# A change to a kernel

A Trainium2 kernel in raw Bass. Each change is traced through the code before it is run; then its result is given, and at the end why.

## The inputs

From the reference program:

~~~python
D_MODEL = 1024
BATCH = 1
SEQ = 256
DEPTH = 2
N_HEADS_A = 8
HEAD_DIM_A = 64
KV_LATENT = 256
IDX_HEADS = 8
IDX_DIM = 64
TOPK_MAX = 256
Q_BLOCK = 128
SSM_D_INNER = 1024
SSM_HEADS = 16
SSM_HEAD_DIM = SSM_D_INNER // SSM_HEADS
SSM_GROUPS = 2
SSM_STATE = 128
SSM_CONV = 4
SSM_CHUNK = 128
SC_WIDTH = D_MODEL
SC_CONV = 3
D_FF = -(-8 * D_MODEL // (3 * 256)) * 256
EPS = 1e-6
A_SIZES = (N_HEADS_A * HEAD_DIM_A, KV_LATENT, IDX_HEADS * IDX_DIM, IDX_DIM, IDX_HEADS)
B_SIZES = (SSM_D_INNER, SSM_D_INNER + 2 * SSM_GROUPS * SSM_STATE, SSM_HEADS)
D_IN_EVEN = sum(A_SIZES) + sum(B_SIZES)
D_OUT_EVEN = N_HEADS_A * HEAD_DIM_A + SSM_D_INNER
DEPTH_2 = 1
HEAD_DIM = 64
FOX_HEADS = 8
SWA_HEADS = 8
SWA_KV_HEADS = 2
SWA_GROUP = SWA_HEADS // SWA_KV_HEADS
WINDOW = 128
ROPE_THETA = 10000.0
N_GROUPS = 8
EXPERTS_PER_GROUP = 8
N_EXPERTS = N_GROUPS * EXPERTS_PER_GROUP
TOP_K = 2
D_EXPERT = D_MODEL // 2
MOE_BLOCK = 128
FOX_W = FOX_HEADS * HEAD_DIM
N_IN = sum(IN_SPLITS)
def setup_inputs(seed=0):
    out = dict(first_inputs(seed))
    for name, value in second_inputs(seed + 1).items():
        if name != "x":
            out[name + "_2"] = value
    return out
def setup_inputs(seed=0):
    import zlib
    import numpy as np
    out = dict(_drawn_inputs(seed))
    spreads = {}
    factors = {'l0_kv_norm': 5.283,
     'l1_ffn_norm': 3.944,
     'b_gate_2': 8.0,
     'attn_sinks_2': 5.156,
     'b_group_2': 8.0,
     'b_expert_2': 7.894,
     'l0_conv_b': 2.671,
     'l0_ssm_norm': 3.369}
    for name, (base, spread) in spreads.items():
        noise = np.random.default_rng([zlib.crc32(name.encode()), seed]).standard_normal(out[name].shape)
        drawn = base * np.exp(spread * noise) if base else spread * noise
        out[name] = __import__('jax').numpy.asarray(drawn.astype(out[name].dtype))
    for name, factor in factors.items():
        out[name] = (out[name] * factor).astype(out[name].dtype)
    return out
~~~

## The kernel

This version passes the check below. Parts that the changes do not touch are left out, as marked.

~~~python
from contextlib import ExitStack
import numpy as np
import concourse.bass as bass
from concourse import mybir
F32 = mybir.dt.float32
F32R = mybir.dt.float32r
I32 = mybir.dt.int32
ALU = mybir.AluOpType
ACT = mybir.ActivationFunctionType
AX_X = mybir.AxisListType.X
P = 128
T = 256
NT = T // P
D = 1024
KD = D // P
# ... lines 16 to 27 left out
D_FF = 2816
NF = D_FF // P
N_GROUPS = 8
PER_GROUP = 8
N_EXPERTS = 64
D_EXPERT = 512
NE = D_EXPERT // P
CAP = 128
SLOTS = 6
# ... lines 37 to 42 stand in the diff
ARENA = 18176
STAT = 1056
LOG1P = [1 / (2 * k + 1) for k in range(8, 0, -1)]
UNITS = [(0, 0, (0, 2, 4, 6), P), (0, 4, (1, 3, 5, 7), P),
         (1, 8, (0, 2), T), (1, 10, (1, 3), T), (1, 12, (4, 6), T), (1, 14, (5, 7), T)]
# ... lines 48 to 60 left out
class PsumOrder:
    def __init__(self, tile_ready, act_drained, dve_drained):
        self.tile_ready = tile_ready
        self.sem = {"act": act_drained, "dve": dve_drained}
        self.at, self.info, self.count = {}, [], {"act": 0, "dve": 0}
        self.n = 0
    def add(self, name, drainer):
        assert name not in self.at, name
        self.at[name] = len(self.info)
        self.n += 1
        self.count[drainer] += 1
        self.info.append((name, drainer, self.n, self.count[drainer]))
    def skip(self):
        self.info.append(None)
    def bank(self, name):
        return self.at[name] % 8
    def ready(self, name):
        return self.tile_ready, self.info[self.at[name]][2]
    def drained(self, name):
        _, drainer, _, k = self.info[self.at[name]]
        return self.sem[drainer], k
    def bank_free(self, name):
        before = self.at[name] - 8
        if before < 0 or self.info[before] is None:
            return None
        return self.drained(self.info[before][0])
class WeightRing:
    def __init__(self, landed):
        self.landed_sem = landed
        self.next = 0
        self.dmas = [0] * SLOTS
        self.last = [None] * SLOTS
        self.unit = {}
    def add(self, name, n_dma, release, slot=None):
        if slot is None:
            slot, self.next = self.next % SLOTS, self.next + 1
        before = self.last[slot]
        self.dmas[slot] += n_dma
        self.unit[name] = (slot, before, 16 * self.dmas[slot])
        self.last[slot] = release
        return slot
    def slot(self, name):
        return self.unit[name][0]
    def landed(self, name):
        slot, _, value = self.unit[name]
# ... lines 106 to 111 stand in the diff
    def __call__(self, ins):
        self.base = self.base + 1
        ins.then_inc(self.sem, 1)
        self.eng.wait_ge(self.sem, self.base)
def program(nc, d, out):
    with ExitStack() as ctx:
        def sb(name, shape, dt=F32):
            return ctx.enter_context(nc.sbuf_tensor(name, shape, dt))
        def sem(name):
            return ctx.enter_context(nc.semaphore(name))
# ... lines 122 to 125 left out
        xn = sb("xn", [P, NT, D])
# ... lines 127 to 129 left out
        with ExitStack() as float32_names:
            ring, xnT, arena = [float32_names.enter_context(nc.sbuf_tensor(name, shape, F32)) for name, shape in (
                ("ring", [P, SLOTS, SLOT]), ("xnT", [P, KD, T]), ("arena", [P, ARENA]))]
        ring_r = [sb(f"ring_r{i}", [P, SLOT], F32R) for i in range(SLOTS)]
        xnT_r, arena_r = sb("xnT_r", [P, KD, T], F32R), sb("arena_r", [P, ARENA], F32R)
# ... lines 135 to 143 left out
        arena_at, stat_at = [0], [0]
        def carve(*shape, of=arena):
            v = part(of, arena_at[0], shape)
            arena_at[0] += int(np.prod(shape))
            return v
# ... lines 149 to 152 left out
        def c(name, a=None, b=None):
            at, width = AT[name]
            a, b = (0, width) if a is None else (a, a + 1 if b is None else b)
            return small[:, at + a:at + b]
# ... lines 157 to 161 left out
        ss, mean, rstd = few(8, NT), few(8, NT), few(8, NT)
# ... lines 163 to 168 left out
        mixT = carve(12, T)
# ... lines 170 to 183 left out
        iw, dt_in, dt, a_dt = few(NT, 8), few(NT, 16), few(NT, 16), few(NT, 16)
        neg_A = few(16)
        acs, acs_exp, end_exp = few(3, 16), few(16), few(16)
        top8 = few(NT, 8)
        sp = few(7, NT * 16)
# ... lines 189 to 199 stand in the diff
        fox_d = carve(2, 512)
        gates = carve(2, KD, T)
        mergedT = xn[:, :, :].rearrange("p a b -> p (a b)").rearrange("p (k t) -> p k t", k=KD)
        stat_mark = stat_at[0]
        stat_at[0] = 240
# ... lines 205 to 209 left out
        arena_at[0] = 0
# ... lines 211 to 230 left out
        psum = ctx.enter_context(nc.psum_tensor("psum", [P, 8, 512], F32))
        small_in, x_in, row_in, router_in = sem("small_in"), sem("x_in"), sem("row_in"), sem("router_in")
        landed = [sem(f"landed{i}") for i in range(SLOTS)]
        tile_ready, act_drained, dve_drained = sem("tile_ready"), sem("act_drained"), sem("dve_drained")
        act_step, dve_step, pool_step = sem("act_step"), sem("dve_step"), sem("pool_step")
        squares, rstd_ready, xn_ready = sem("squares"), sem("rstd_ready"), sem("xn_ready")
        part_used = sem("part_used")
        kv_sq, kv_rstd, ckv_ready = sem("kv_sq"), sem("kv_rstd"), sem("ckv_ready")
        pads_zero = sem("pads_zero")
        logits_masked, probs_raw, sums_inverted, probs_ready = (
            sem("logits_masked"), sem("probs_raw"), sem("sums_inverted"), sem("probs_ready"))
        conv_sum, conv_done = sem("conv_sum"), sem("conv_done")
        il_used, ssm_y, end_sub = sem("il_used"), sem("ssm_y"), sem("end_sub")
        sp_abs, sp_exp, a_ready, a_log_exp = sem("sp_abs"), sem("sp_exp"), sem("a_ready"), sem("a_log_exp")
        xdt_ready, decays_ready = sem("xdt_ready"), sem("decays_ready")
        seg_ready, seg_exp, ssm_w = sem("seg_ready"), sem("seg_exp"), sem("ssm_w")
        state_ready, y_sq, y_rstd, y_ready = sem("state_ready"), sem("y_sq"), sem("y_rstd"), sem("y_ready")
        f_abs, f_exp, log_f_ready = sem("f_abs"), sem("f_exp"), sem("log_f_ready")
        angles, sincos, roped = sem("angles"), sem("sincos"), sem("roped")
# ... lines 250 to 255 stand in the diff
        x_rows, m_sel, m_xg, m_xg_hi, m_xg_lo = sem("x_rows"), sem("m_sel"), sem("m_xg"), sem("m_xg_hi"), sem("m_xg_lo")
        m_small, m_selT, m_gate = sem("m_small"), sem("m_selT"), sem("m_gate")
        m_hi, m_lo, m_unit, m_silu, m_h = sem("m_hi"), sem("m_lo"), sem("m_unit"), sem("m_silu"), sem("m_h")
        m_turned, m_hT_hi, m_hT_lo = sem("m_turned"), sem("m_hT_hi"), sem("m_hT_lo")
# ... lines 260 to 269 stand in the diff
                    before(u)
                    O.add(f"{kind}_l{u}", "dve")
                if 1 <= u <= len(UNITS):
                    O.add(f"{kind}_t{u - 1}", "act")
                if u >= 2:
                    O.add(f"{kind}_o{u - 2}", "dve")
        def plan_out(name):
            for tc, h in RES:
# ... lines 278 to 352 left out
        W = WeightRing(landed)
        for n, last in (("iq", "iq1"), ("misc", "misc1"), ("q", "q1"), ("xb0", "xb1"), ("xb1", "xb3"), ("xb2", "xb5"),
                        ("z0", "z10"), ("z1", "z11")):
            W.add(n, 1, O.ready(last))
        W.add("kv", 2, O.ready("v1"))
        parts = [0]
        def part_release():
            parts[0] += 1
            return part_used, parts[0]
        def plan_rows(name, n, tiles):
# ... lines 363 to 380 stand in the diff
            W.add(n, 1, O.ready(last))
        plan_rows("out2", 2, "out2")
        MOE = []
        for e in range(PER_GROUP):
            MOE += [("w1", e), ("w3", e)] + ([("w2", e - 1)] if e else [])
        MOE.append(("w2", PER_GROUP - 1))
        assert len(MOE) == 3 * PER_GROUP and len(MOE) % SLOTS == 0
        MOE_SLOT = [(W.next + u) % SLOTS for u in range(len(MOE))]
# ... lines 389 to 392 left out
        def slot8(s, n=512):
            return ring[:, s, 0:KD * n].rearrange("p (k n) -> p k n", k=KD)
        def bank(name):
            return psum[:, O.bank(name), :]
# ... lines 397 to 402 stand in the diff
            cc, hq = i // 4, i % 4
            return O.ready(f"y{cc}{hq // 2}") if hq % 2 else (ssm_y, 2 * cc + hq // 2 + 1)
        NORMS = {0: 0, 1: 1, 2: 2, 3: 3, "first": 4, 4: 5, 5: 6, "last": 7}
        GAIN = ["attn_norm", "ffn_norm", "l1_norm", "ffn1_norm", "attn2_norm", "moe_norm"]
# ... lines 407 to 409 left out
        def hi_lo_passes(x_hi, x_lo, u_hi, u_lo):
            return ((x_hi, u_hi), (x_hi, u_lo), (x_lo, u_hi))
        PREFETCH = MOE[:SLOTS]
        @block.sync
        def _(sp):
# ... lines 415 to 418 left out
            def load(name, *pieces):
                if W.vacated(name):
                    sp.wait_ge(*W.vacated(name))
                for dst, src in pieces:
                    sp.dma_start(dst, src).then_inc(landed[W.slot(name)], 16)
# ... lines 424 to 428 left out
            def ffn(n, gate, up, down):
# ... lines 430 to 476 left out
            def expert_load(kind, e, u):
                slot = MOE_SLOT[u]
                if kind == "w2":
                    dst, src = unit_rows_at(slot), d["w2"][bass.ds(e * NE, NE)].rearrange("k p n -> p k n")
                else:
                    dst, src = ring[:, slot, :], d[kind][bass.ds(e, 1)].rearrange("a p n -> p (a n)")
# ... lines 483 to 516 left out
        def _(pe):
            mm = nc.tensor.matmul
            seen = [0]
            def begin(name):
                if O.bank_free(name):
                    pe.wait_ge(*O.bank_free(name))
            def end(name, ins):
                seen[0] += 1
                assert O.ready(name)[1] == seen[0], name
                ins.then_inc(tile_ready, 1)
            def norm_T(n):
                pe.wait_ge(xn_ready, NT * (n + 1))
                for j in range(4):
                    name = f"norm{n}_{j}"
                    begin(name)
                    for kk in range(2):
                        for tc in range(NT):
                            at = kk * T + tc * P
# ... lines 535 to 541 stand in the diff
                begin(name)
                for m in range(count):
                    for k in range(KD):
                        last = mm(bank(name)[:, m * T:(m + 1) * T], w[:, k, (first + m) * P:(first + m + 1) * P],
                                  xnT[:, k, :], start=(k == 0), stop=(k == KD - 1))
                end(name, last)
            def tokens(name, unit, tc, width, n=512):
                w = slot8(W.slot(unit), n)
# ... lines 550 to 554 left out
            def out_rows(name, src, n):
                for tc, h in RES:
                    begin(f"{name}_{tc}{h}")
                for kc in range(4 * n):
                    unit = f"{name}w{kc // 4}"
                    if kc % 4 == 0:
                        pe.wait_ge(*W.landed(unit))
                    for tc, h in RES:
                        last = mm(bank(f"{name}_{tc}{h}"), src[:, kc, tc * P:(tc + 1) * P],
                                  unit_rows(unit)[:, kc % 4, h * 512:(h + 1) * 512],
# ... lines 565 to 570 stand in the diff
                K = KINDS[kind] * NU
                def logits(u):
                    tc, _, heads, w = UNITS[u]
                    name = f"{kind}_l{u}"
                    begin(name)
                    for i, h in enumerate(heads):
# ... lines 577 to 588 left out
                def mix(u):
                    tc, _, heads, w = UNITS[u]
                    name = f"{kind}_o{u}"
                    pe.wait_ge(*O.drained(f"{kind}_t{u}"))
# ... lines 593 to 609 left out
            def ffn(n):
                norm_T(2 * n + 1)
                normed(2 * n + 1)
                base = O.at[f"ffn{n}_11"] + 1
                gu = [psum[:, (base + b) % 8, :] for b in range(2)]
# ... lines 615 to 648 stand in the diff
                pe.wait_ge(ffn_h, (n + 1) * NF)
                down(NF - 1, s[(NF - 1) % FFN_RING], stop=True)
            pe.wait_ge(small_in, 32)
            norm_T(0)
            normed(0)
            pe.wait_ge(*W.landed("iq"))
            for j in range(2):
                channels(f"iq{j}", "iq", 2 * j)
            pe.wait_ge(*W.landed("misc"))
# ... lines 658 to 666 left out
            for name in ("iq0", "iq1", "ik"):
                pe.wait_ge(*O.drained(name))
# ... lines 669 to 676 left out
            pe.wait_ge(*W.landed("q"))
# ... lines 678 to 768 left out
            pe.wait_ge(*O.drained("B_tok"))
# ... lines 770 to 784 left out
            for j in range(4):
                name = f"yT{j}"
                begin(name)
                for kk in range(2):
                    for tc in range(NT):
                        at = kk * T + tc * P
                        last = nc.tensor.transpose(bank(name)[:, at:at + P],
                                                   y_tok[:, tc, (2 * j + kk) * P:(2 * j + kk + 1) * P], ident)
                end(name, last)
            for j in (2, 3):
                pe.wait_ge(*O.drained(f"yT{j}"))
            out_rows("out0", mixT, 3)
            ffn(0)
# ... lines 798 to 817 stand in the diff
            for n in ("fq", "fk"):
                pe.wait_ge(*W.landed(n))
                for j in range(2):
                    channels(f"{n}{j}", n, 2 * j)
            pe.wait_ge(*W.landed("fv"))
            for tc in range(NT):
                tokens(f"fv{tc}", "fv", tc, 512)
            pe.wait_ge(*W.landed("misc2"))
            for tc in range(NT):
                tokens(f"misc2_{tc}", "misc2", tc, 264, 264)
            pe.wait_ge(*W.landed("sq"))
            for tc in range(NT):
                tokens(f"sq{tc}", "sq", tc, 512)
            for n in ("gf", "gs"):
                for j in range(4):
                    if j % 2 == 0:
                        pe.wait_ge(*W.landed(f"{n}{j // 2}"))
# ... lines 835 to 840 left out
            def forget_sums(u):
                tc, _, heads, wd = UNITS[u]
# ... lines 843 to 914 left out
            def expert_in(u, n):
                kind, e = MOE[u]
                pe.wait_ge(m_lo, n * NM + (u + 1))
                dst = psum[:, (H1_BANK if kind == "w1" else H3_BANK)[e % 2], :]
                u_hi, u_lo = w_hi[:, u % HI_SLOTS, :], ring_r[MOE_SLOT[u]]
# ... lines 920 to 925 left out
            def expert_out(u, n, halfway=lambda: None):
# ... lines 927 to 929 left out
                u_hi, u_lo = w_hi[:, u % HI_SLOTS, :], ring_r[MOE_SLOT[u]]
# ... lines 931 to 940 left out
            def gather(n):
                pe.wait_ge(m_sel, n + 1)
                for k in range(KD):
                    dst = psum[:, XG_BANK[k // 4], (k % 4) * CAP:(k % 4 + 1) * CAP]
# ... lines 945 to 988 left out
        def _(act):
            A = nc.scalar.activation
            def square(n, source):
                for tc in range(NT):
                    act.wait_ge(*source(tc))
                    A(xn[:, tc, :], x[:, tc, :], ACT.Square, accum_out=ss[:, NORMS[n], tc:tc + 1]).then_inc(squares, 1)
            def added(name):
                return lambda tc: O.drained(f"{name}_{tc}1")
            def norm_T(n):
                for j in (0, 2):
                    act.wait_ge(*O.ready(f"norm{n}_{j}"))
                    for kk in range(2):
# ... lines 1001 to 1006 stand in the diff
                if len(dst.shape) == 3:
                    src = src.rearrange("p (a b) -> p a b", a=dst.shape[1])
                A(dst, src, func).then_inc(act_drained, 1)
            def attention(kind):
                K = KINDS[kind]
                def probs(u):
# ... lines 1013 to 1015 left out
                    if u >= 2:
                        act.wait_ge(*O.ready(f"{kind}_t{u - 2}"))
# ... lines 1018 to 1022 left out
                    if kind == "swa":
                        act.wait_ge(sink_sub, u + 1)
                        A(sink_e[:, at:at + nh], sink_d[:, at:at + nh], ACT.Exp).then_inc(sink_exp, 1)
                for u in range(NU + 1):
                    if u < NU:
                        probs(u)
# ... lines 1029 to 1040 stand in the diff
            act.wait_ge(*O.ready("iq0"))
            copy("iq0", iqT[:, 0:2, :])
            copy("ik", ikT, T)
            for tc in range(NT):
                act.wait_ge(*O.drained(f"misc{tc}"))
                A(work[:, tc, :], ckv[:, tc, :], ACT.Square, accum_out=ss_kv[:, tc, :]).then_inc(kv_sq, 1)
# ... lines 1047 to 1053 left out
            A(sp[:, 1, :], sp[:, 0, :], ACT.Exp, scale=-1.0).then_inc(sp_exp, 1)
            A(neg_A, c("A_log"), ACT.Exp).then_inc(a_log_exp, 1)
# ... lines 1056 to 1062 left out
            for j in range(6):
                if j >= 2:
                    act.wait_ge(conv_sum, j - 1)
                act.wait_ge(*O.ready(f"xb{j}"))
                A(xp[:, j % 2, :, 3:259], bank2(f"xb{j}"), ACT.Copy).then_inc(act_drained, 1)
# ... lines 1068 to 1087 left out
            A(end_exp, sp[:, 2, 0:16], ACT.Exp).then_inc(decays_ready, 1)
            A(acs_exp, acs[:, 1, :], ACT.Exp).then_inc(decays_ready, 1)
            def seg(i):
                act.wait_ge(*O.drained(f"bc{i // 4}{i % 4}"))
                if i >= 2:
                    act.wait_ge(ssm_w, i - 1)
                A(pr[:, i % 2, :], lm[:, i % 2, :], ACT.Exp).then_inc(seg_exp, 1)
# ... lines 1095 to 1100 left out
            for i in range(4):
                cc, g = i // 2, i % 2
                act.wait_ge(y_gated, i + 1)
                A(xs[:, cc, g * 512:(g + 1) * 512], y_tok[:, cc, g * 512:(g + 1) * 512], ACT.Square,
                  accum_out=ssg[:, cc, g:g + 1]).then_inc(y_sq, 1)
            for j in (0, 2):
                act.wait_ge(*O.ready(f"yT{j}"))
                for kk in range(2):
# ... lines 1109 to 1119 stand in the diff
            norm_T(4)
            copy("fq0", qT[:, 0:2, :])
            copy("fk0", kT[:, 0:2, :])
            for tc in range(NT):
                copy(f"fv{tc}", v_tok[:, tc, :])
            for tc in range(NT):
                act.wait_ge(*O.ready(f"misc2_{tc}"))
                A(f_in[:, tc, :], bank(f"misc2_{tc}")[:, 0:8], ACT.Copy)
                A(rope_x[:, tc, 512:640], bank(f"misc2_{tc}")[:, 8:136], ACT.Copy)
                A(sv[:, tc, :], bank(f"misc2_{tc}")[:, 136:264], ACT.Copy).then_inc(act_drained, 1)
            act.wait_ge(f_abs, 1)
            A(f_u, f_tmp[:, 0, :], ACT.Exp, scale=-1.0).then_inc(f_exp, 1)
# ... lines 1132 to 1134 left out
            A(sin_t[:, :, :], red[:, :, :], ACT.Sin).then_inc(sincos, 1)
            A(cos_t[:, :, :], cosr[:, :, :], ACT.Sin).then_inc(sincos, 1)
            for gi, n in enumerate(("gf", "gs")):
                for j in range(4):
                    act.wait_ge(*O.ready(f"{n}{j}"))
# ... lines 1140 to 1175 left out
            with act.Fori(0, passes) as p:
# ... lines 1177 to 1179 left out
                with act.Fori(0, N_GROUPS) as g:
                    n = act.snap(p * N_GROUPS + g)
                    for u, (kind, e) in enumerate(MOE):
# ... lines 1183 to 1192 left out
                        if kind == "w1":
                            act.wait_ge(m_unit, n * NM + (u + 1))
                            A(h_e[:, e % 2, :], psum[:, H1_BANK[e % 2], :], ACT.Silu).then_inc(m_silu, 1)
# ... lines 1196 to 1200 left out
                    for i in range(2):
                        A(y_hi[:, i * 512:(i + 1) * 512], psum[:, Y_BANK[i], :], ACT.Copy).then_inc(m_y_hi, 1)
# ... lines 1203 to 1207 left out
        def _(dve):
            V = nc.vector
            step = Steps(dve, dve_step)
            def drain(name, ins):
                ins.then_inc(dve_drained, 1)
                dve.wait_ge(*O.drained(name))
            def norm(n):
                for tc in range(NT):
                    dve.wait_ge(rstd_ready, NT * NORMS[n] + tc + 1)
                    V.tensor_scalar(xn[:, tc, :], x[:, tc, :], rstd[:, NORMS[n], tc:tc + 1], None,
                                    ALU.mult).then_inc(xn_ready, 1)
                for j in (1, 3):
                    dve.wait_ge(*O.ready(f"norm{n}_{j}"))
                    for kk in range(2):
                        k = 2 * j + kk
# ... lines 1223 to 1228 stand in the diff
                    dve.wait_ge(rstd_ready, NT * NORMS[n] + tc + 1)
                    V.scalar_tensor_tensor(x[:, tc, :], x[:, tc, :], rstd[:, NORMS[n], tc:tc + 1], norm_row[:, :],
                                           ALU.mult, ALU.mult).then_inc(done, 1)
                    dve.wait_ge(done, tc + 1)
            def add_out(name):
                for tc, h in RES:
                    tile = f"{name}_{tc}{h}"
                    dve.wait_ge(*O.ready(tile))
                    part_x = x[:, tc, h * 512:(h + 1) * 512]
                    drain(tile, V.tensor_tensor(part_x, part_x, bank(tile), ALU.add))
            def copy(name, dst):
                dve.wait_ge(*O.ready(name))
# ... lines 1241 to 1243 left out
                drain(name, V.tensor_copy(dst, src))
# ... lines 1245 to 1255 left out
            def attention(kind, mask_of, dst):
                K = KINDS[kind]
                def masked(u):
# ... lines 1259 to 1272 left out
                    dve.wait_ge(*O.ready(name))
                    dst_l = lm[:, u % 2, :].rearrange("p (a b) -> p a b", a=nh)
                    drain(name, V.scalar_tensor_tensor(dst_l, bank(name).rearrange("p (a b) -> p a b", a=nh), DH ** -0.5,
# ... lines 1276 to 1281 left out
                    if kind == "swa":
                        V.tensor_tensor(sink_d[:, col:col + nh], sinks, m, ALU.subtract).then_inc(sink_sub, 1)
# ... lines 1284 to 1292 left out
                def mixed(u):
                    tc, _, heads, w = UNITS[u]
                    nh, a = len(heads), DH * (heads[0] % 2)
                    name = f"{kind}_o{u}"
                    dve.wait_ge(*O.ready(name))
                    out_u = dst[a:a + DH, heads[0] // 2:heads[0] // 2 + nh, tc * P:(tc + 1) * P]
                    src = bank(name)[a:a + DH, 0:nh * P].rearrange("p (a b) -> p a b", a=nh)
                    drain(name, V.tensor_copy(out_u, src))
                for u in range(NU + 2):
                    if u < NU:
                        masked(u)
                    if 1 <= u <= NU:
                        invert(u - 1)
# ... lines 1306 to 1319 stand in the diff
            copy("iq1", iqT[:, 2:4, :])
            for tc in range(NT):
                name = f"misc{tc}"
                dve.wait_ge(*O.ready(name))
                step(V.tensor_scalar(iw[:, tc, :], bank(name)[:, 256:264], DH ** -0.5 * HEADS ** -0.5, None, ALU.mult))
                step(V.tensor_tensor(dt_in[:, tc, :], bank(name)[:, 264:280], c("dt_bias"), ALU.add))
                drain(name, V.tensor_copy(ckv[:, tc, :], bank(name)[:, 0:256]))
# ... lines 1327 to 1332 left out
            for u, (tc, _, heads, w) in enumerate(UNITS):
                dve.wait_ge(*O.drained(f"il{u}"))
# ... lines 1335 to 1390 left out
            def gather(cc, g):
# ... lines 1392 to 1395 left out
                drain(f"y{cc}{g}", V.tensor_tensor(y, bank(f"y{cc}{g}"), xs[:, cc, cols], ALU.add))
                if cc == 1:
                    dve.wait_ge(*O.ready(f"yo{g}"))
                    t = y_part[:, 0, :]
                    dve.wait_ge(decays_ready, 2)
                    drain(f"yo{g}", V.tensor_tensor(t.rearrange("p (a b) -> p a b", a=8),
# ... lines 1402 to 1422 left out
            for j in (1, 3):
                dve.wait_ge(*O.ready(f"yT{j}"))
                for kk in range(2):
                    k = 2 * j + kk
# ... lines 1427 to 1439 stand in the diff
                step(V.tensor_scalar(sc_conv[:, b, :], cv[:, b, 2:T + 2], c("sc_w", 2 * KD + j), None, ALU.mult))
                for tap in (1, 0):
# ... lines 1442 to 1450 stand in the diff
            for tc in range(NT):
                step(V.tensor_scalar(ang[:, tc, :], c("freq"), pos_f[:, tc:tc + 1], None, ALU.mult))
            step(V.tensor_scalar(rope_k[:, :, :], ang[:, :, :], 1 / (2 * np.pi), ROUND, ALU.mult, ALU.add))
            step(V.tensor_scalar(rope_k[:, :, :], rope_k[:, :, :], ROUND, None, ALU.subtract))
# ... lines 1455 to 1461 left out
            dve.wait_ge(*O.drained("misc2_1"))
# ... lines 1463 to 1471 left out
            dve.wait_ge(*O.ready("fox_c"))
            drain("fox_c", V.tensor_copy(fox_c[:, :, :], bank("fox_c")[:, 0:16].rearrange("p (a b) -> p a b", a=NT)))
            attention("fox", lambda tc: causal_mask[tc], mixT[:, 0:4, :])
            attention("swa", lambda tc: window_mask[tc], mixT[:, 4:8, :])
            for j in range(4):
                for gi, n in enumerate(("pf", "ps")):
                    dve.wait_ge(*O.ready(f"{n}{j}"))
                    drain(f"{n}{j}", V.tensor_tensor(lm[:, gi, :].rearrange("p (a b) -> p a b", a=2), bank2(f"{n}{j}"),
# ... lines 1480 to 1599 left out
        def _(pool):
# ... lines 1601 to 1605 left out
            def norm(n):
                for tc in range(NT):
                    r = NORMS[n]
                    pool.wait_ge(squares, NT * r + tc + 1)
                    inverse_root(ss[:, r, tc:tc + 1], mean[:, r, tc:tc + 1], rstd[:, r, tc:tc + 1], D, rstd_ready)
# ... lines 1611 to 1687 left out
def layout(i):
# ... lines 1689 to 1694 left out
    q, kk = np.arange(P)[:, None], np.arange(P)[None, :]
# ... lines 1696 to 1715 left out
    for name, (at, width) in AT.items():
# ... lines 1717 to 1754 left out
~~~

## The check

Each version is built for the chip and then run in the instruction-level simulator with its race detector on. The run must end, and the outputs must be finite and agree with the reference within bounds. A version can fail by a data race, a semaphore race, a deadlock, NaN or inf, wrong values, a read of memory that it has not written, or a refusal by the build. The simulator fills memory that was never written with NaN and refuses most reads of bytes that still belong to an earlier tile.

## Change 1, to the kernel above

~~~diff
--- before.py
+++ after.py
@@ -37,6 +37,7 @@
 SLOT = 4096
 HI_SLOTS = 3
 FFN_RING = 4
+FFN_WORDS = 3072
 PI = 3.1415925
 TWO_PI = (6.28125, 0.0019350051879882812, 3.019915981956753e-07)
 ROUND = 12582912.0
@@ -106,6 +107,25 @@
         return self.landed_sem[slot], value
     def vacated(self, name):
         return self.unit[name][1]
+class SplitOrder:
+    def __init__(self, high, low):
+        self.high_sem, self.low_sem = high, low
+        self.unit = {}
+    def add(self, name, at, words, release):
+        before = [r for a, w, r in self.places() if a < at + words and at < a + w]
+        self.unit[name] = (len(self.unit) + 1, at, words, release, before)
+    def places(self):
+        return [(at, words, release) for _, at, words, release, _ in self.unit.values()]
+    def high(self, name):
+        return self.high_sem, self.unit[name][0]
+    def low(self, name):
+        return self.low_sem, self.unit[name][0]
+    def vacated(self, name):
+        last = {}
+        for semaphore, value in self.unit[name][4]:
+            at = max(value, last[semaphore.name][1]) if semaphore.name in last else value
+            last[semaphore.name] = (semaphore, at)
+        return list(last.values())
 class Steps:
     def __init__(self, eng, sem):
         self.eng, self.sem, self.base = eng, sem, 0
@@ -189,11 +209,14 @@
         ssg, mean_g, rstd_g = few(NT, 2), few(NT, 2), few(NT, 2)
         ss_kv, mean_kv, rstd_kv = few(NT, 1), few(NT, 1), few(NT, 1)
         arena_at[0] = 0
-        sg_f, h_f = carve(2, T), carve(2, T)
+        xn_lo = carve(KD, T, of=arena_r)
+        sg_f, h_f, h_hi, h_lo = carve(2, T), carve(2, T), carve(2, T, of=arena_r), carve(2, T, of=arena_r)
+        arena_at[0] = KD * T
         c_sb, cv, sc_conv = carve(2, T), carve(2, T + 2), carve(2, T)
-        scT = carve(KD, T)
+        sc_hi, sc_lo = carve(KD, T, of=arena_r), carve(KD, T, of=arena_r)
+        HIGH = [ARENA - FFN_WORDS * (i + 1) for i in range(FFN_RING)]
+        HIGH_OUT1 = [HIGH[2], ARENA - SLOT]
         arena_at[0] = shared
-        mixT2 = mixT[:, 0:8, :]
         arena_at[0] = shared - 4 * T
         sqT, skT, sv = carve(4, T), carve(2, T), carve(NT, P)
         rope_x, rope_a, rope_b = carve(NT, 640), carve(640), carve(640)
@@ -250,6 +273,8 @@
         sink_sub, sink_exp = sem("sink_sub"), sem("sink_exp")
         merged = sem("merged")
         ffn_in, ffn_silu, ffn_h, ffn_part = sem("ffn_in"), sem("ffn_silu"), sem("ffn_h"), sem("ffn_part")
+        h_made, h_rounded, sc_split = sem("h_made"), sem("h_rounded"), sem("sc_split")
+        x_high, w_high, w_low = sem("x_high"), sem("w_high"), sem("w_low")
         sc_ready, x_final, scaled_ready = sem("sc_ready"), sem("x_final"), sem("scaled_ready")
         y_gated = sem("y_gated")
         r_sub, r_exp, r_gate, r_pass = sem("r_sub"), sem("r_exp"), sem("r_gate"), sem("r_pass")
@@ -260,10 +285,11 @@
         m_y_hi, m_y_lo, m_sc, m_scd = sem("m_y_hi"), sem("m_y_lo"), sem("m_sc"), sem("m_scd")
         moe_done, out_ready, out_sent = sem("moe_done"), sem("out_ready"), sem("out_sent")
         O = PsumOrder(tile_ready, act_drained, dve_drained)
+        SPLIT_NORMS = {1: 0, 2: 1, 3: 2}
         RES = [(tc, h) for tc in range(NT) for h in range(2)]
         def plan_norm(n):
             for j in range(4):
-                O.add(f"norm{n}_{j}", "act" if j % 2 == 0 else "dve")
+                O.add(f"norm{n}_{j}", "dve" if n in SPLIT_NORMS or j % 2 else "act")
         def plan_attention(kind, before=lambda u: None):
             for u in range(len(UNITS) + 2):
                 if u < len(UNITS):
@@ -363,18 +389,24 @@
             for i in range(n):
                 W.add(f"{name}w{i}", 1, O.ready(f"{tiles}_11") if i == n - 1 else part_release())
         plan_rows("out0", 3, "out0")
-        FFN_SLOT = {}
+        FFN_SLOT, FFN_HIGH = {}, {0: HIGH, 1: [HIGH[2], HIGH[0], HIGH[1], HIGH[3]]}
+        S = SplitOrder(w_high, w_low)
         def plan_ffn_weights(n):
             for j in range(NF):
                 first = W.next
                 slot = (first + j % FFN_RING) % SLOTS
-                W.add(f"ffn{n}_{j}", 3, (ffn_part, n * (NF - 1) + j + 1) if j < NF - 1 else O.ready(f"ffn{n}_11"), slot)
+                release = (ffn_part, n * (NF - 1) + j + 1) if j < NF - 1 else O.ready(f"ffn{n}_11")
+                W.add(f"ffn{n}_{j}", 3, release, slot)
+                S.add(f"ffn{n}_{j}", FFN_HIGH[n][j % FFN_RING], FFN_WORDS, release)
             FFN_SLOT[n] = [(W.next + b) % SLOTS for b in range(FFN_RING)]
             W.next += FFN_RING
         plan_ffn_weights(0)
         for j in range(KD):
             W.add(f"l1_{j}", 1, O.ready(f"b{j}"))
+            S.add(f"l1_{j}", HIGH[(j + 2) % 3], FFN_WORDS, O.ready(f"b{j}"))
         plan_rows("out1", 2, "out1")
+        for i in range(2):
+            S.add(f"out1w{i}", HIGH_OUT1[i], SLOT, W.last[W.slot(f"out1w{i}")])
         plan_ffn_weights(1)
         for n, last in (("fq", "fq1"), ("fk", "fk1"), ("fv", "fv1"), ("misc2", "misc2_1"), ("sq", "sq1"),
                         ("gf0", "gf1"), ("gf1", "gf3"), ("gs0", "gs1"), ("gs1", "gs3"), ("pf", "pf3"), ("ps", "ps3")):
@@ -397,6 +429,9 @@
         def bank2(name, w=T):
             return bank(name)[:, 0:2 * w].rearrange("p (a b) -> p a b", a=2)
         block = ctx.enter_context(nc.Block())
+        def high_half(name):
+            at, words = S.unit[name][1:3]
+            return arena_r[:, at:at + words]
         def unit_rows(name):
             return ring[:, W.slot(name), :].rearrange("p (k n) -> p k n", k=4)
         def y_rows_used(i):
@@ -535,7 +570,7 @@
                             last = nc.tensor.transpose(bank(name)[:, at:at + P], xn[:, tc, 2 * j + kk::KD], ident)
                     end(name, last)
             def normed(n):
-                for j in (2, 3):
+                for j in ((3,) if n in SPLIT_NORMS else (2, 3)):
                     pe.wait_ge(*O.drained(f"norm{n}_{j}"))
             def channels(name, unit, first, count=2, n=512):
                 w = slot8(W.slot(unit), n)
@@ -565,6 +600,24 @@
                                   start=(kc == 0), stop=(kc == 4 * n - 1))
                         if kc == 4 * n - 1:
                             end(f"{name}_{tc}{h}", last)
+                    if kc % 4 == 3 and kc < 4 * n - 1:
+                        last.then_inc(part_used, 1)
+            def out_rows_split(name, src_hi, src_lo, n):
+                for tc, h in RES:
+                    begin(f"{name}_{tc}{h}")
+                for kc in range(4 * n):
+                    unit = f"{name}w{kc // 4}"
+                    if kc % 4 == 0:
+                        pe.wait_ge(*S.low(unit))
+                    u_hi, u_lo = high_half(unit), ring_r[W.slot(unit)]
+                    for tc in range(NT):
+                        for i, (a, b) in enumerate(hi_lo_passes(src_hi, src_lo, u_hi, u_lo)):
+                            for h in range(2):
+                                at = kc % 4 * D + h * 512
+                                last = mm(bank(f"{name}_{tc}{h}"), a[:, kc, tc * P:(tc + 1) * P], b[:, at:at + 512],
+                                          start=(kc == 0 and i == 0), stop=(kc == 4 * n - 1 and i == 2))
+                                if kc == 4 * n - 1 and i == 2:
+                                    end(f"{name}_{tc}{h}", last)
                     if kc % 4 == 3 and kc < 4 * n - 1:
                         last.then_inc(part_used, 1)
             def attention(kind, q, k_of, v_of, before=lambda u: None):
@@ -615,34 +668,36 @@
                 for tc, h in RES:
                     begin(f"ffn{n}_{tc}{h}")
                 def gate_up(b, slot):
-                    w = ring[:, slot, 0:2048].rearrange("p (g k n) -> p g k n", g=2, k=KD)
+                    u_hi, u_lo = arena_r[:, FFN_HIGH[n][b % FFN_RING]:][:, 0:FFN_WORDS], ring_r[slot]
                     for m in range(2):
                         for k in range(KD):
-                            last = mm(gu[b % 2][:, m * T:(m + 1) * T], w[:, m, k, :], xnT[:, k, :],
-                                      start=(k == 0), stop=(k == KD - 1))
+                            for i, (a, w) in enumerate(hi_lo_passes(xnT_r, xn_lo, u_hi, u_lo)):
+                                last = mm(gu[b % 2][:, m * T:(m + 1) * T], w[:, (m * KD + k) * P:(m * KD + k + 1) * P],
+                                          a[:, k, :], start=(k == 0 and i == 0), stop=(k == KD - 1 and i == 2))
                     last.then_inc(ffn_in, 1)
                 def down(b, slot, start=False, stop=False):
-                    for tc, h in RES:
-                        last = mm(bank(f"ffn{n}_{tc}{h}"), h_f[:, b % 2, tc * P:(tc + 1) * P],
-                                  ring[:, slot, 2048 + h * 512:2560 + h * 512], start=start, stop=stop,
-                                  skip_group_check=True)
-                        if stop:
-                            end(f"ffn{n}_{tc}{h}", last)
+                    u_hi, u_lo = arena_r[:, FFN_HIGH[n][b % FFN_RING]:][:, 0:FFN_WORDS], ring_r[slot]
+                    for tc in range(NT):
+                        for i, (a, w) in enumerate(hi_lo_passes(h_hi, h_lo, u_hi, u_lo)):
+                            for h in range(2):
+                                last = mm(bank(f"ffn{n}_{tc}{h}"), a[:, b % 2, tc * P:(tc + 1) * P],
+                                          w[:, 2048 + h * 512:2560 + h * 512], start=(start and i == 0),
+                                          stop=(stop and i == 2), skip_group_check=True)
+                                if stop and i == 2:
+                                    end(f"ffn{n}_{tc}{h}", last)
                     if not stop:
                         last.then_inc(ffn_part, 1)
                 s = FFN_SLOT[n]
-                pe.wait_ge(*W.landed(f"ffn{n}_0"))
-                gate_up(0, s[0])
-                pe.wait_ge(*W.landed(f"ffn{n}_1"))
-                gate_up(1, s[1])
+                for j in range(2):
+                    pe.wait_ge(*S.low(f"ffn{n}_{j}"))
+                    gate_up(j, s[j])
                 pe.wait_ge(ffn_h, n * NF + 1)
                 down(0, s[0], start=True)
                 with pe.Fori(0, NF // FFN_RING) as i:
                     for b in range(1, FFN_RING + 1):
                         nxt = b + 1
                         slot = s[nxt % FFN_RING]
-                        if b < FFN_RING or True:
-                            pe.wait_ge(landed[slot], i * (16 * 3) + W.landed(f"ffn{n}_{nxt}")[1])
+                        pe.wait_ge(w_low, i * FFN_RING + S.low(f"ffn{n}_{nxt}")[1])
                         gate_up(nxt, slot)
                         pe.wait_ge(ffn_h, i * FFN_RING + (n * NF + b + 1))
                         down(b, s[b % FFN_RING])
@@ -798,20 +853,21 @@
             norm_T(2)
             normed(2)
             for j in range(KD):
-                pe.wait_ge(*W.landed(f"l1_{j}"))
-                w = ring[:, W.slot(f"l1_{j}"), 0:3072].rearrange("p (k m n) -> p k m n", k=KD, m=3)
+                pe.wait_ge(*S.low(f"l1_{j}"))
+                u_hi, u_lo = high_half(f"l1_{j}"), ring_r[W.slot(f"l1_{j}")]
+                def third(dst, m):
+                    for k in range(KD):
+                        for i, (a, w) in enumerate(hi_lo_passes(xnT_r, xn_lo, u_hi, u_lo)):
+                            last = mm(dst, w[:, (3 * k + m) * P:(3 * k + m + 1) * P], a[:, k, :],
+                                      start=(k == 0 and i == 0), stop=(k == KD - 1 and i == 2))
+                    return last
                 begin(f"cv{j}")
-                for m in range(2):
-                    for k in range(KD):
-                        last = mm(bank(f"cv{j}")[:, m * T:(m + 1) * T], w[:, k, m, :], xnT[:, k, :],
-                                  start=(k == 0), stop=(k == KD - 1))
-                end(f"cv{j}", last)
+                third(bank(f"cv{j}")[:, 0:T], 0)
+                end(f"cv{j}", third(bank(f"cv{j}")[:, T:2 * T], 1))
                 begin(f"b{j}")
-                for k in range(KD):
-                    last = mm(bank(f"b{j}")[:, 0:T], w[:, k, 2, :], xnT[:, k, :], start=(k == 0), stop=(k == KD - 1))
-                end(f"b{j}", last)
-            pe.wait_ge(*O.drained(f"b{KD - 1}"))
-            out_rows("out1", scT, 2)
+                end(f"b{j}", third(bank(f"b{j}")[:, 0:T], 2))
+            pe.wait_ge(sc_split, KD)
+            out_rows_split("out1", sc_hi, sc_lo, 2)
             ffn(1)
             norm_T(4)
             normed(4)
@@ -1001,6 +1057,19 @@
                         k = 2 * j + kk
                         last = A(xnT[:, k, :], bank(f"norm{n}_{j}")[:, kk * T:(kk + 1) * T], ACT.Copy, scale=c(GAIN[n], k))
                     last.then_inc(act_drained, 1)
+            def norm_T_hi(n):
+                for j in range(4):
+                    act.wait_ge(*O.ready(f"norm{n}_{j}"))
+                    for kk in range(2):
+                        k = 2 * j + kk
+                        last = A(xnT_r[:, k, :], bank(f"norm{n}_{j}")[:, kk * T:(kk + 1) * T], ACT.Copy, scale=c(GAIN[n], k))
+                    last.then_inc(x_high, 1)
+            def split(name):
+                act.wait_ge(*W.landed(name))
+                for release in S.vacated(name):
+                    act.wait_ge(*release)
+                hi = high_half(name)
+                A(hi, ring[:, W.slot(name), 0:hi.shape[-1]], ACT.Copy).then_inc(w_high, 1)
             def copy(name, dst, width=512, func=ACT.Copy):
                 act.wait_ge(*O.ready(name))
                 src = bank(name)[:, 0:width]
@@ -1029,12 +1098,21 @@
                     if u >= 1:
                         copy(f"{kind}_t{u - 1}", pT[:, (u - 1) % 2, :])
             def ffn(n):
-                norm_T(2 * n + 1)
+                norm_T_hi(2 * n + 1)
                 base = O.at[f"ffn{n}_11"] + 1
-                with act.Fori(0, NF // 2) as i:
-                    for b in range(2):
-                        act.wait_ge(ffn_in, i * 2 + (n * NF + b + 1))
-                        A(sg_f[:, b, :], psum[:, (base + b) % 8, 0:T], ACT.Silu).then_inc(ffn_silu, 1)
+                def silu(i, b):
+                    act.wait_ge(ffn_in, i * FFN_RING + (n * NF + b + 1))
+                    A(sg_f[:, b % 2, :], psum[:, (base + b % 2) % 8, 0:T],
+                      ACT.Silu).then_inc(ffn_silu, 1)
+                with act.Fori(0, NF // FFN_RING) as i:
+                    for b in range(FFN_RING):
+                        nxt, slot = b + 2, FFN_SLOT[n][(b + 2) % FFN_RING]
+                        act.wait_ge(landed[slot], i * (16 * 3) + W.landed(f"ffn{n}_{nxt}")[1])
+                        A(arena_r[:, FFN_HIGH[n][nxt % FFN_RING]:][:, 0:FFN_WORDS], ring[:, slot, 0:FFN_WORDS],
+                          ACT.Copy).then_inc(w_high, 1)
+                        silu(i, b)
+                for b in range(2):
+                    silu(NF // FFN_RING, b)
             act.wait_ge(small_in, 32)
             square(0, lambda tc: (x_in, 16))
             norm_T(0)
@@ -1109,11 +1187,22 @@
                     k = 2 * j + kk
                     last = A(mixT[:, 4 + k, :], bank(f"yT{j}")[:, kk * T:(kk + 1) * T], ACT.Copy, scale=c("ssm_norm", k))
                 last.then_inc(act_drained, 1)
+            act.wait_ge(*O.ready("yT3"))
+            for j in range(2):
+                split(f"ffn0_{j}")
             square(1, added("out0"))
             ffn(0)
+            split("l1_0")
             square(2, added("ffn0"))
-            norm_T(2)
+            split("l1_1")
+            norm_T_hi(2)
+            for j in range(2, KD):
+                split(f"l1_{j}")
+            split("out1w0")
+            split("out1w1")
+            split("ffn1_0")
             square(3, added("out1"))
+            split("ffn1_1")
             ffn(1)
             square("first", added("ffn1"))
             square(4, lambda tc: (x_final, tc + 1))
@@ -1223,6 +1312,25 @@
                         last = V.tensor_scalar(xnT[:, k, :], bank(f"norm{n}_{j}")[:, kk * T:(kk + 1) * T], c(GAIN[n], k),
                                                None, ALU.mult)
                     last.then_inc(dve_drained, 1)
+            def split(name):
+                dve.wait_ge(*S.high(name))
+                hi, slot = high_half(name).bitcast(F32), W.slot(name)
+                words = hi.shape[-1]
+                V.tensor_tensor(ring_r[slot][:, 0:words], ring[:, slot, 0:words], hi, ALU.subtract).then_inc(w_low, 1)
+            def norm_lo(n, meanwhile=lambda: None):
+                for tc in range(NT):
+                    dve.wait_ge(rstd_ready, NT * NORMS[n] + tc + 1)
+                    V.tensor_scalar(xn[:, tc, :], x[:, tc, :], rstd[:, NORMS[n], tc:tc + 1], None,
+                                    ALU.mult).then_inc(xn_ready, 1)
+                meanwhile()
+                for j in range(4):
+                    dve.wait_ge(x_high, 4 * SPLIT_NORMS[n] + j + 1)
+                    for kk in range(2):
+                        k = 2 * j + kk
+                        last = V.scalar_tensor_tensor(xn_lo[:, k, :], bank(f"norm{n}_{j}")[:, kk * T:(kk + 1) * T],
+                                                      c(GAIN[n], k), xnT_r[:, k, :].bitcast(F32), ALU.mult,
+                                                      ALU.subtract)
+                    last.then_inc(dve_drained, 1)
             def scaled_norm(n, done, row):
                 dve.wait_ge(row_in, row)
                 for tc in range(NT):
@@ -1306,14 +1414,27 @@
                     if u >= 2:
                         mixed(u - 2)
             def ffn(n):
-                norm(2 * n + 1)
+                norm_lo(2 * n + 1, lambda: split(f"ffn{n}_1"))
                 base = O.at[f"ffn{n}_11"] + 1
-                with dve.Fori(0, NF // 2) as i:
-                    for b in range(2):
-                        dve.wait_ge(ffn_silu, i * 2 + (n * NF + b + 1))
-                        V.tensor_tensor(h_f[:, b, :], sg_f[:, b, :], psum[:, (base + b) % 8, T:2 * T],
-                                        ALU.mult).then_inc(ffn_h, 1)
-                add_out(f"ffn{n}")
+                def hidden(i, b):
+                    j, b = i * FFN_RING + (n * NF + b + 1), b % 2
+                    dve.wait_ge(ffn_silu, j)
+                    V.tensor_tensor(h_f[:, b, :], sg_f[:, b, :], psum[:, (base + b) % 8, T:2 * T],
+                                    ALU.mult).then_inc(h_made, 1)
+                    dve.wait_ge(h_made, j)
+                    V.tensor_copy(h_hi[:, b, :], h_f[:, b, :]).then_inc(h_rounded, 1)
+                    dve.wait_ge(h_rounded, j)
+                    V.tensor_tensor(h_lo[:, b, :], h_f[:, b, :], h_hi[:, b, :].bitcast(F32), ALU.subtract).then_inc(ffn_h, 1)
+                with dve.Fori(0, NF // FFN_RING) as i:
+                    for b in range(FFN_RING):
+                        nxt, slot = b + 2, FFN_SLOT[n][(b + 2) % FFN_RING]
+                        dve.wait_ge(w_high, i * FFN_RING + S.high(f"ffn{n}_{nxt}")[1])
+                        V.tensor_tensor(ring_r[slot][:, 0:FFN_WORDS], ring[:, slot, 0:FFN_WORDS],
+                                        arena_r[:, FFN_HIGH[n][nxt % FFN_RING]:][:, 0:FFN_WORDS].bitcast(F32),
+                                        ALU.subtract).then_inc(w_low, 1)
+                        hidden(i, b)
+                for b in range(2):
+                    hidden(NF // FFN_RING, b)
             dve.wait_ge(small_in, 32)
             dve.wait_ge(x_in, 16)
             norm(0)
@@ -1427,13 +1548,17 @@
                     last = V.tensor_scalar(mixT[:, 4 + k, :], bank(f"yT{j}")[:, kk * T:(kk + 1) * T], c("ssm_norm", k),
                                            None, ALU.mult)
                 last.then_inc(dve_drained, 1)
+            split("ffn0_0")
             add_out("out0")
             ffn(0)
-            norm(2)
+            split("l1_0")
+            add_out("ffn0")
+            norm_lo(2, lambda: split("l1_1"))
             step(V.memset(cv[:, :, 0:2], 0.0))
             for j in range(KD):
                 b = j % 2
                 name = f"cv{j}"
+                split(f"l1_{j + 2}" if j + 2 < KD else f"out1w{j + 2 - KD}")
                 dve.wait_ge(*O.ready(name))
                 step(V.tensor_copy(c_sb[:, b, :], bank(name)[:, 0:T]))
                 drain(name, V.tensor_tensor(cv[:, b, 2:T + 2], c_sb[:, b, :], bank(name)[:, T:2 * T], ALU.mult))
@@ -1442,9 +1567,14 @@
                     step(V.scalar_tensor_tensor(sc_conv[:, b, :], cv[:, b, tap:tap + T], c("sc_w", tap * KD + j),
                                                 sc_conv[:, b, :], ALU.mult, ALU.add))
                 dve.wait_ge(*O.ready(f"b{j}"))
-                drain(f"b{j}", V.tensor_tensor(scT[:, j, :], sc_conv[:, b, :], bank(f"b{j}")[:, 0:T], ALU.mult))
+                drain(f"b{j}", V.tensor_tensor(sc_conv[:, b, :], sc_conv[:, b, :], bank(f"b{j}")[:, 0:T], ALU.mult))
+                step(V.tensor_copy(sc_hi[:, j, :], sc_conv[:, b, :]))
+                V.tensor_tensor(sc_lo[:, j, :], sc_conv[:, b, :], sc_hi[:, j, :].bitcast(F32),
+                                ALU.subtract).then_inc(sc_split, 1)
+            split("ffn1_0")
             add_out("out1")
             ffn(1)
+            add_out("ffn1")
             scaled_norm("first", x_final, 16)
             norm(4)
             step(V.tensor_copy(pos_f, pos[:, :]))
~~~

### Trace

1. Hunks in order.
- `FFN_WORDS = 3072`.
- Class `SplitOrder`: counts for `w_high`, `w_low`, plus overlap releases.
- Arena: `xn_lo`, `h_hi`, `h_lo`, `sc_hi`, `sc_lo`, `HIGH`, `HIGH_OUT1`; `scT` and `mixT2` go.
- Six semaphores.
- `plan_norm`: norms 1 to 3 drained by DVE.
- `S.add` for ffn, l1 and out1 units.
- `high_half`.
- PE: `normed`, `out_rows_split`, three-pass `gate_up`, `down` and l1.
- ACT: `norm_T_hi`, `split`, new ffn loop.
- DVE: `split`, `norm_lo`, new ffn loop, `add_out` moved out of `ffn`, l1 split.

2. Arena words.
- `xn_lo` 0..2048, `sg_f` ..2560, `h_f` ..3072, `h_hi` ..3584, `h_lo` ..4096.
- From 2048 again: `c_sb` ..2560, `cv` ..3076, `sc_conv` ..3588, `sc_hi` ..5636, `sc_lo` ..7684.
- `HIGH` = 15104, 12032, 8960, 5888. `HIGH_OUT1` = 8960..13056 and 14080..18176.
- All fit 18176. HIGH[3] (5888..8960) crosses `sc_lo`, and `h_lo` crosses `sc_hi`; both are followed below.

3. Do ACT and DVE issue splits in `S.add` order? Planned: ffn0_0..21 are 1..22, l1 23..30, out1w 31..32, ffn1 33..54.
- ACT: ffn0_0, ffn0_1, loop nxt = 4i+b+2 (2..21 for i 0..4), l1_0, l1_1, l1_2..7, out1w0, out1w1, ffn1_0, ffn1_1, loop.
- DVE: ffn0_0, ffn0_1 in `meanwhile`, 2..21, l1_0, l1_1, then at j=0..5 l1_2..7, j=6 out1w0, j=7 out1w1, ffn1_0, ffn1_1, loop.
Both match, so each count names its unit.

4. In-place low half: does DVE overwrite `ring` before ACT has read it? `dve.wait_ge(*S.high(name))` follows the ACT copy's own increment, and the output lies on exactly the input's addresses. PE waits `S.low`, which carries the ACT write with it. `hi.shape[-1]` is 3072, or 4096 for out1, the extents the old readers used.

5. ffn loop, ring and high reuse. ACT waits `landed[slot]`, i*48 plus the value for nxt; each unit adds three DMAs of 16. The slot's planned release is `ffn_part` of j-4, so landing of nxt=6 follows down(2), and HIGH[2] was read by that same down. The sync loop's lines are left out. Last trip: i=4, b=3, nxt=21, index 1, which is PE's final `down(NF - 1, ...)` with 21 % 4 = 1. PE's `w_low` wait is i*4 plus the static value: right.

6. Loop deadlock? For nxt=6, ACT needs down(2). PE needs gate_up(3), whose split is done, and ffn_h 3, from hidden(2). DVE has run hidden 0..3 before it waits for split 6. This holds on every trip. The tail `silu(5, b)` gives 21 and 22. In `hidden` the right-hand side uses the old `b`, so j is correct before `b % 2`.

7. Double buffers. hidden(2) rewrites `h_hi[0]`: it waits silu 3, hence ffn_in 3 from gate_up(2), issued after down(0). Matmuls complete in program order, as the Trainium skill states under TensorE. `h_f` and `sg_f` close the same way. gate_up(2) writes gu[0] only after ffn_h 1, whose op follows the last PSUM read. `h_made` and `h_rounded` order the same-engine read-after-writes that the Trainium skill's VectorE page warns about.

8. First ffn0 splits. HIGH[0] and HIGH[1] have no `S.vacated` entries; ACT waits `O.ready("yT3")`, so PE has finished the transposes of `y_tok` and all that PE waited for before them. PE may still read `mixT` for out0. Its start is set in left-out lines, as are `shared` and the masks' places; nothing printed puts them above 12032. Landing: ffn0_0 sits at sequence 12, after z0 at 6, which is released long before; no cycle. ffn0_2 and ffn0_3 come after `norm_T_hi(1)`, so after out0.

9. l1 releases. l1_0 at 8960 waits ffn_part 19; l1_1 at 15104 waits 21; l1_2 at 12032 waits ffn0_21's ready; l1_3 waits b0. DVE at j=1 waits l1_3, thus b0, which needs only l1_0's low and a free bank. At j=6, out1w0 overlaps indices 2 and 1, so b6; PE's b6 needs l1_6 low (made at j=4) and tiles eight back drained. At j=7, out1w1 needs b7, with l1_7 made at j=5. No cycle.

10. `add_out("ffn0")` now follows DVE `split("l1_0")`. ACT splits l1_0 before `square(2, ...)`, which waits for add_out. Its ring slot, f+4, was out0w1's. Had ACT squared first there would be a cycle; the printed order avoids it. In norm 3, ACT does ffn1_0 on out1w0's part_used, then square 3, then ffn1_1 on out1's last tile; DVE follows the same order.

11. ffn1_2 at 12032 crosses both out1 halves. In the ACT loop it follows `norm_T_hi(3)`, whose transposes PE issues after out1. ffn1_3 at 5888 over `sc_lo` has the same cover, and `h_lo` over `sc_hi` is later still. The missing `vacated` in the loop is therefore covered.

12. Norm drains. ACT adds four to `x_high` per norm, and indices 0, 1, 2 give 4, 8, 12. DVE reads the bank after ACT and then increments `dve_drained`, so bank reuse covers both readers. DVE reads bank j while ACT reads j+1: different banks. Waiting only j=3 on PE covers the earlier ones, since DVE is FIFO. `scalar_tensor_tensor` has one PSUM tensor and one SBUF tensor, within the skill's PSUM rule.

13. PSUM groups. In `third`, the second start clears the bits of a bank whose first half has already stopped; no later accumulation goes there. `down` has separate banks for h and starts only at i=0 of the first unit. `end` runs (0,0),(0,1),(1,0),(1,1), which is RES order. Weight indices m*KD+k and 3k+m reproduce the old rearranges.

14. Sc path. `sc_conv` is rewritten in place and drained, copied under `step`, then subtracted into `sc_lo`, which increments `sc_split`. PE waits 8. The next write of the same `sc_conv` buffer is two columns later, past many DVE waits. Operands given to float32r matmuls are all written as float32r by ACT or DVE; `.bitcast(F32)` serves only DVE reads.

15. Removed names: `scT` has no printed reader left. `mixT2` has none in the printed lines, and DVE writes `mixT[:, 0:4]` and `[4:8]` directly; PE's later lines are left out.

16. Weighing: no fault is met in the printed lines. The riskiest new access is the ACT loop's write to HIGH[3] over `sc_lo`, closed by `act.wait_ge(*O.ready(f"norm{n}_{j}"))` after out1. What remains is the unseen arena placement. The forecast is that the run ends and agrees with the reference.

Verdict before the run: it passes the check (chance of passing: 80 in 100).

### Result

The version passed the check.

## Why change 1 passed

A near version read memory that it had not written, or went out of bounds:

~~~text
RuntimeError: Attempt to read data for sbuf tensor arena (id: 16) accessed memory that's potentially conflicting with
  - arena_r (line 139, 
~~~

From that version to this one:

~~~diff
--- before.py
+++ after.py
@@ -430,7 +430,7 @@
             return bank(name)[:, 0:2 * w].rearrange("p (a b) -> p a b", a=2)
         block = ctx.enter_context(nc.Block())
-        def high_half(name, dtype=F32R):
+        def high_half(name):
             at, words = S.unit[name][1:3]
-            return arena_r[:, at:at + words] if dtype == F32R else arena[:, at:at + words]
+            return arena_r[:, at:at + words]
         def unit_rows(name):
             return ring[:, W.slot(name), :].rearrange("p (k n) -> p k n", k=4)
@@ -1315,5 +1315,5 @@
             def split(name):
                 dve.wait_ge(*S.high(name))
-                hi, slot = high_half(name, F32), W.slot(name)
+                hi, slot = high_half(name).bitcast(F32), W.slot(name)
                 words = hi.shape[-1]
                 V.tensor_tensor(ring_r[slot][:, 0:words], ring[:, slot, 0:words], hi, ALU.subtract).then_inc(w_low, 1)
@@ -1329,5 +1329,6 @@
                         k = 2 * j + kk
                         last = V.scalar_tensor_tensor(xn_lo[:, k, :], bank(f"norm{n}_{j}")[:, kk * T:(kk + 1) * T],
-                                                      c(GAIN[n], k), xnT[:, k, :], ALU.mult, ALU.subtract)
+                                                      c(GAIN[n], k), xnT_r[:, k, :].bitcast(F32), ALU.mult,
+                                                      ALU.subtract)
                     last.then_inc(dve_drained, 1)
             def scaled_norm(n, done, row):
@@ -1430,5 +1431,5 @@
                         dve.wait_ge(w_high, i * FFN_RING + S.high(f"ffn{n}_{nxt}")[1])
                         V.tensor_tensor(ring_r[slot][:, 0:FFN_WORDS], ring[:, slot, 0:FFN_WORDS],
-                                        arena[:, FFN_HIGH[n][nxt % FFN_RING]:][:, 0:FFN_WORDS],
+                                        arena_r[:, FFN_HIGH[n][nxt % FFN_RING]:][:, 0:FFN_WORDS].bitcast(F32),
                                         ALU.subtract).then_inc(w_low, 1)
                         hidden(i, b)
~~~

The fragile place is the subtraction that forms each low half. ACT writes the rounded high half under the float32r name `arena_r`, and DVE must read the same words back as float32. `arena` and `arena_r` are two tensors over shared bytes.

In `split` the line `hi, slot = high_half(name).bitcast(F32), W.slot(name)` changes only the dtype and keeps the tensor that was written. The ffn loop does the same with `[:, 0:FFN_WORDS].bitcast(F32)`, and `norm_lo` with `xnT_r[:, k, :].bitcast(F32)`.

The near version read `arena[:, at:at + words]`, `arena[:, FFN_HIGH[n][nxt % FFN_RING]:]` and `xnT[:, k, :]`. Its message refuses a read of `arena` as potentially conflicting with `arena_r`. Likely the first such read is in `split("ffn0_0")`; the message does not name the instruction. The `xnT` read is the same kind of fault, but no run shows it being refused.

The deciding rule comes from the message: in the simulator, bytes that still belong to one tensor name are not to be read under another; most such reads are refused. Order was not at stake, since `dve.wait_ge(*S.high(name))` stands in both versions. The same addresses would be read either way, so harm on a chip is not shown (not run).

The trace in hindsight. The forecast was right. Recounted: `HIGH` is 15104, 12032, 8960, 5888; `sc_lo` ends at 7684; the ffn1 units are 33 to 54; l1_0 and out0w1 share ring slot 4.

Steps 3 to 6 and 9 to 11 close the orders and reuses. The near version's danger is met only in step 14, whose clause "`.bitcast(F32)` serves only DVE reads" records the right form without testing what a read through `arena` or `xnT` would do. Step 1 does not list those reads.

Step 8 rested on left-out lines for the arena placement, step 5 on the unseen sync loop, and step 15 on PE's unseen reads. The pass settles these doubts for the simulator.

To carry over. When a change writes rounded values through a float32r tensor laid over a float32 one, check that each read-back uses the written tensor with `.bitcast(F32)`, and not the other name for the same bytes.
